# A change to a kernel

A Trainium2 kernel in Tile for eight cores. Each change is traced through the code before it is run; then its result is given, and at the end why.

## The inputs

From the reference program:

~~~python
D_MODEL = 2048
BATCH = 1
SEQ = 256
DEPTH = 2
D_CONV = D_MODEL // 2
CONV_WIDTH = 31
D_POOL = D_MODEL // 2
POOL_WINDOWS = (2, 4, 8, 16)
POOL_GROUP = D_POOL // len(POOL_WINDOWS)
D_SHORT = D_MODEL
SHORT_WIDTH = 3
D_FF = -(-8 * D_MODEL // (3 * 256)) * 256
N_EVEN = (DEPTH + 1) // 2
N_ODD = DEPTH // 2
EPS = 1e-6
kernel_name = 'hybrid_conformer_pool_shortconv_block'
_drawn_inputs = setup_float32
def setup_float32(seed: int = 0) -> dict:
    key = jax.random.key(0)
    ks = jax.random.split(key, 20)
    d = D_MODEL
    x = jax.random.normal(ks[0], (BATCH, SEQ, d), jnp.float32)
    mix_norm_e = 1.0 + 0.02 * jax.random.normal(ks[1], (N_EVEN, d), jnp.float32)
    w_in_e = _normal(ks[2], (N_EVEN, d, 2 * D_CONV + D_POOL), d)
    conv_w_e = _normal(ks[3], (N_EVEN, CONV_WIDTH, D_CONV), CONV_WIDTH)
    conv_b_e = 0.02 * jax.random.normal(ks[4], (N_EVEN, D_CONV), jnp.float32)
    ln_g_e = 1.0 + 0.02 * jax.random.normal(ks[5], (N_EVEN, D_CONV), jnp.float32)
    ln_b_e = 0.02 * jax.random.normal(ks[6], (N_EVEN, D_CONV), jnp.float32)
    w_pool_e = _normal(ks[7], (N_EVEN, len(POOL_WINDOWS), POOL_GROUP, POOL_GROUP), POOL_GROUP)
    pool_scale_e = 1.0 + 0.02 * jax.random.normal(ks[8], (N_EVEN, D_POOL), jnp.float32)
    w_out_e = _normal(ks[9], (N_EVEN, D_CONV + D_POOL, d), D_CONV + D_POOL)
    mix_norm_o = 1.0 + 0.02 * jax.random.normal(ks[10], (N_ODD, d), jnp.float32)
    w_in_o = _normal(ks[11], (N_ODD, d, 3 * D_SHORT), d)
    conv_w_o = _normal(ks[12], (N_ODD, SHORT_WIDTH, D_SHORT), SHORT_WIDTH)
    w_out_o = _normal(ks[13], (N_ODD, D_SHORT, d), D_SHORT)
    ffn_norm = 1.0 + 0.02 * jax.random.normal(ks[14], (DEPTH, d), jnp.float32)
    w_gate = _normal(ks[15], (DEPTH, d, D_FF), d)
    w_up = _normal(ks[16], (DEPTH, d, D_FF), d)
    w_down = _normal(ks[17], (DEPTH, D_FF, d), D_FF)
    final_norm = 1.0 + 0.02 * jax.random.normal(ks[18], (d,), jnp.float32)
    return {'x': x, 'mix_norm_e': mix_norm_e, 'w_in_e': w_in_e, 'conv_w_e': conv_w_e,
            'conv_b_e': conv_b_e, 'ln_g_e': ln_g_e, 'ln_b_e': ln_b_e, 'w_pool_e': w_pool_e,
            'pool_scale_e': pool_scale_e, 'w_out_e': w_out_e, 'mix_norm_o': mix_norm_o,
            'w_in_o': w_in_o, 'conv_w_o': conv_w_o, 'w_out_o': w_out_o, 'ffn_norm': ffn_norm,
            'w_gate': w_gate, 'w_up': w_up, 'w_down': w_down, 'final_norm': final_norm}
def setup_float32(seed=0):
    import zlib
    import numpy as np
    out = dict(_drawn_inputs(seed))
    spreads = {}
    factors = {'mix_norm_e': 2.921,
     'ln_g_e': 19.951,
     'ln_b_e': 21.259,
     'pool_scale_e': 4.055,
     'mix_norm_o': 2.696,
     'ffn_norm': 2.831,
     'final_norm': 8.082,
     'conv_b_e': 4.981}
    for name, (base, spread) in spreads.items():
        noise = np.random.default_rng([zlib.crc32(name.encode()), seed]).standard_normal(out[name].shape)
        drawn = base * np.exp(spread * noise) if base else spread * noise
        out[name] = __import__('jax').numpy.asarray(drawn.astype(out[name].dtype))
    for name, factor in factors.items():
        out[name] = (out[name] * factor).astype(out[name].dtype)
    return out
def setup_inputs():
    return {k: jnp.asarray(v).astype(jnp.bfloat16) for k, v in setup_float32(0).items()}
~~~

## The kernel

This version passes the check below. Parts that the changes do not touch are left out, as marked.

~~~python
import numpy as np
import concourse.bass as bass
from concourse import mybir
from concourse.libnrt import PhysicalAddress, get_dma_mask_from_physical, logical_to_physical_core_id
BF = mybir.dt.bfloat16
F32 = mybir.dt.float32
ALU = mybir.AluOpType
ACT = mybir.ActivationFunctionType
S8 = ("core_a", "core_b", "hbm")
P8 = ("core_b", "hbm", "core_a")
T = 128
EPS = 1e-6
def input_shard_spec():
    return {
        "x": (None, None, "core_a"),
        "mix_norm_e": (None, "core_a"),
        "w_in_e": (None, "core_a", None),
        "conv_w_e": (None, None, P8),
        "conv_b_e": (None, P8),
        "ln_g_e": (None, P8),
        "ln_b_e": (None, P8),
        "w_pool_e": (None, ("core_b", "hbm"), None, "core_a"),
# ... lines 23 to 33 left out
def _bands():
    t = np.arange(256)
    out = np.zeros((8, 128, 2, 256), np.float32)
    for r in range(8):
        w = (2, 4, 8, 16)[r % 4]
        cnt = np.minimum(t + 1, w).astype(np.float32)
        src, dst = t[:, None], t[None, :]
        b = ((src <= dst) & (src > dst - w)) / cnt[None, :] - (src == dst)
        out[r] = b.reshape(2, 128, 256).transpose(1, 0, 2)
    return out
def kernel(tc, ins, outs):
# ... lines 45 to 53 left out
    def rsqrt(pool, y, x, shape):
        t = pool.tile(shape, F32, name=f"rsq{shape[1]}")
        nc.vector.tensor_scalar(y.bitcast(I32), x.bitcast(I32), -0.5, float(0x5F376908), op0=ALU.mult, op1=ALU.add)
        for c in (1.5008789, 1.5000006):
            nc.vector.scalar_tensor_tensor(t[:], y, -0.5, y, op0=ALU.mult, op1=ALU.mult)
            nc.vector.tensor_tensor(t[:], t[:], x, op=ALU.mult)
            nc.vector.scalar_tensor_tensor(y, t[:], c, y, op0=ALU.add, op1=ALU.mult)
    loads = []
    window = [1 << 20]
    def wload(o, i, after=None):
        ins_ = nc.sync.dma_start(out=o, in_=i)
        if after is not None:
            tc.add_manual_dep(
                ins_.ins,
                after.ins.name,
                mybir.DependencyInfo(mybir.DependencyClass.Sync, mybir.DependencyReason.DATA),
                reason="hold weight loads behind an exchange",
            )
        size = 2 * int(np.prod(o.shape))
        ahead = size
        for prev, psize in reversed(loads):
            ahead += psize
            if ahead > window[0] + psize:
                tc.add_manual_dep(
                    ins_.ins,
                    prev.ins.name,
                    mybir.DependencyInfo(mybir.DependencyClass.Sync, mybir.DependencyReason.DATA),
                    reason="pace weight loads",
                )
                break
        loads.append((ins_, size))
        return ins_
    with (
        tc.sbuf_pool(name="keep", bufs=1) as keep,
        tc.sbuf_pool(name="tmp", bufs=2) as tmp,
        tc.psum_pool(name="psA", bufs=4) as psA,
        tc.psum_pool(name="psB", bufs=2) as psB,
        tc.psum_pool(name="psC", bufs=2) as psC,
    ):
        ident = keep.tile([128, 128], BF, name="ident")
        identf = keep.tile([128, 128], F32, name="identf")
        ones = keep.tile([128, 128], BF, name="ones")
        onesf = keep.tile([128, 128], F32, name="onesf")
        colw = keep.tile([128, 2], BF, name="colw")
        mhalf = keep.tile([128, 1], F32, name="mhalf")
        epst = keep.tile([128, 1], F32, name="epst")
        spinw = keep.tile([128, 128], BF, name="spinw")
        warm = keep.tile([128, 1], F32, name="warm")
        vec1 = keep.tile([128, 8], F32, name="vec1")
        vrow1 = keep.tile([8, 128], BF, name="vrow1")
        junk2 = keep.tile([128, 2], F32, name="junk2")
        veca = keep.tile([128, 31], F32, name="veca")
        vrowa = keep.tile([31, 128], BF, name="vrowa")
        NV = 16
        vrow = keep.tile([NV, 128], BF, name="vrow")
        vec = keep.tile([128, NV], F32, name="vec")
        gfin = keep.tile([128, 256], BF, name="gfin")
        h = [keep.tile([128, 2, T], F32, name=f"h{s}") for s in range(2)]
        hg = [keep.tile([128, 2, T], F32, name=f"hg{s}") for s in range(2)]
        htok = [hg[s][:].rearrange("p j t -> p (j t)") for s in range(2)]
        statr = [keep.tile([128, 8, 3], F32, name=f"statr{s}") for s in range(2)]
        pr = [keep.tile([128, 8, T], BF, name=f"pr{s}") for s in range(2)]
        ar = [keep.tile([128, 8, T], BF, name=f"ar{s}") for s in range(2)]
        hr = [[keep.tile([128, 8, 2 * T], BF, name=f"hr0_{s}") for s in range(2)],
              [keep.tile([128, 8, 2 * T + 2], BF, name=f"hr1_{s}") for s in range(2)]]
        hr.append(hr[0])
        sr = [[keep.tile([128, T], BF, name=f"sr{l}_{s}") for s in range(2)] for l in range(3)]
        fsr = [keep.tile([128, 8, 2], F32, name=f"fsr{s}") for s in range(2)]
        g0r = [keep.tile([128, 8, 3 * T], BF, name=f"g0r{s}") for s in range(2)]
        g1r = [keep.tile([128, 8, 2 * T], BF, name=f"g1r{s}") for s in range(2)]
        ghr = [keep.tile([128, 4, T], BF, name=f"ghr{s}") for s in range(2)]
        yr = [[pr[s], ar[s]] for s in range(2)]
        fr = hr[1]
        ssr = [keep.tile([128, 8, 1], F32, name=f"ssr{s}") for s in range(2)]
        swr = [keep.tile([128, 2 * T], BF, name="swr0"), keep.tile([128, 2 * T + 512], BF, name="swr1")]
        shared = [*ssr, *swr, *statr, *pr, *ar, *hr[0], *hr[1], *sr[0], *sr[1], *sr[2], *g0r, *g1r, *ghr, *fsr]
        gu0 = keep.tile([128, 16, 2, 384], BF, name="gu0")
        gu1 = keep.tile([128, 16, 2, 320], BF, name="gu1")
        wd = keep.tile([128, 8, 5, 256], BF, name="wd")
        wdh = keep.tile([128, 4, 256], BF, name="wdh")
        wo_e = keep.tile([128, 16, 256], BF, name="wo_e")
        sem_at = [0]
        NSEM = 34
        with tc.collective(
            replica_groups=[list(range(8))], shared_outs=[t[:] for t in shared], sems=NSEM
        ) as cc, tc.manual_schedule(engines={mybir.EngineType.PE, mybir.EngineType.Pool, mybir.EngineType.DVE, mybir.EngineType.Activation, mybir.EngineType.SP}):
            held = {}
            def swap(dst, src):
                sem = cc.sems[sem_at[0]]
                sem_at[0] += 1
                counts = set()
                for arm in tc.SwitchCoreId([mybir.EngineType.Pool], n=512):
                    to = PhysicalAddress.from_phys(
                        logical_to_physical_core_id(arm.logical ^ 4, arm.node_id_4, trn_type="TRN2"), node_id=arm.node_id_4
                    )
                    mask = get_dma_mask_from_physical(arm.pa.phys, to.phys)
                    cc.remote_dma(dst, src, remote_sem=sem, pid=to.pnc, routing_id=to.rid, dma_engine_mask=mask)
                    counts.add(bin(mask).count("1"))
                (n,) = counts
                cc.wait_inc(sem, n, acquire=[dst])
            def bcast(dst, src, pattern, hold=None, flush=True, **kw):
                key = hold if hold is not None else "one"
                if key not in held:
                    held[key] = [cc.sems[sem_at[0]], 0, []]
                    sem_at[0] += 1
                g = held[key]
                g[1] += cc.remote_dma_broadcast_einops(dst, src, remote_sem=g[0], repeat=pattern, **kw)
                g[2].append(dst)
                if flush:
                    cc.wait_inc(g[0], g[1], acquire=g[2])
                    del held[key]
            with tc.sbuf_pool(name="early", bufs=1) as early:
                xt = [early.tile([128, 1024], BF, name=f"xt{s}") for s in range(2)]
                xT = [early.tile([128, 8, T], BF, name=f"xT{s}") for s in range(2)]
                diag = early.tile([128, 31, 128], BF, name="diag")
                wgv = early.tile([128, 8, 2, 256], BF, name="wgv")
                wb = early.tile([128, 8, 256], BF, name="wb")
                wp = early.tile([128, 2, 128], BF, name="wp")
                band = early.tile([128, 2, 256], BF, name="band")
                aext = early.tile([128, 30 + 256], BF, name="aext")
                bt = [early.tile([128, 256], BF, name=f"bt{s}") for s in range(2)]
                x2 = ins["x"][0]
                win = ins["w_in_e"][0]
                def winsec(base):
                    return win[:, bass.ds((pid % 4) * 256 + base, 256)].rearrange("(k p) c -> p k c", p=128)
                sc, gp = nc.scalar, nc.gpsimd
                sc.dma_start(out=xt[0][:], in_=x2[0:128, :])
                sc.dma_start(out=ident[:], in_=ident_d[:])
                sc.dma_start(out=vrow1[:], in_=ins["mix_norm_e"][0].rearrange("(a b) -> a b", b=128))
                sc.dma_start(out=vrowa[:], in_=ins["conv_w_e"][0])
                nc.vector.memset(spinw[:], 0.0)
                nc.vector.memset(mhalf[:], -0.5)
                nc.vector.memset(epst[:], EPS)
                nc.vector.memset(warm[:], 0.0)
                half = v_pid // 4
                nc.vector.memset(junk2[:, bass.ds(half, 1)], 0.0)
                nc.vector.memset(junk2[:, bass.ds(1 - half, 1)], 0.0)
                sc.activation(warm[:], warm[:], ACT.Sigmoid)
                for k0 in (0, 4):
                    for i, base in enumerate((1024, 0)):
                        wload(wgv[:, k0:k0 + 4, i, :], winsec(base)[:, k0:k0 + 4, :])
                wload(xt[1][:], x2[128:256, :])
                window[0] = 704 << 10
                for k0 in (0, 4):
                    wload(wb[:, k0:k0 + 4, :], winsec(2048)[:, k0:k0 + 4, :])
                sy = nc.sync
                sy.dma_start(out=vrow[0:1, :], in_=ins["conv_b_e"][:])
                sy.dma_start(out=vrow[1:2, :], in_=ins["ln_g_e"][:])
                sy.dma_start(out=vrow[2:3, :], in_=ins["ln_b_e"][:])
                sy.dma_start(out=vrow[3:4, :], in_=ins["pool_scale_e"][:])
                sy.dma_start(out=vrow[4:8, :], in_=ins["ffn_norm"].rearrange("l (a b) -> (l a) b", b=128))
                sy.dma_start(out=vrow[8:10, :], in_=ins["mix_norm_o"][0].rearrange("(a b) -> a b", b=128))
                sy.dma_start(out=vrow[10:16, :], in_=ins["conv_w_o"][0].rearrange("k (a b) -> (k a) b", b=128))
                wload(band[:], bands[bass.ds(pid, 1)].rearrange("o p s t -> (o p) s t"))
                wload(wp[:], ins["w_pool_e"][0, 0].rearrange("(p i) c -> p i c", i=2))
                window[0] = 704 << 10
                woe = ins["w_out_e"][0].rearrange("(k p) c -> p k c", p=128)
                for k0 in (8, 12, 0, 4):
                    wload(wo_e[:, k0:k0 + 4, :], woe[:, k0:k0 + 4, :])
                KS = [*range(0, 16, 2), *range(1, 16, 2)]
                CHUNKS = ((0, 4), (4, 8), (8, 12), (12, 14), (14, 16))
                def kslice(k0, k1):
                    return slice(KS[k0], KS[k1 - 1] + 1, 2)
                def pieces(chunks):
                    return [(k, min(k + 2, k1)) for k0, k1 in chunks for k in range(k0, k1, 2)]
                def load_g0(l, chunks=CHUNKS, after=None):
                    g_ = ins["w_gate"][l].rearrange("(k p) c -> p k c", p=128)
                    u_ = ins["w_up"][l].rearrange("(k p) c -> p k c", p=128)
                    for k0, k1 in pieces(chunks):
                        ks = kslice(k0, k1)
                        wload(gu0[:, ks, 0, :], g_[:, ks, 0:384], after)
                        wload(gu0[:, ks, 1, :], u_[:, ks, 0:384], after)
                def load_g1(l, chunks, after=None):
                    g_ = ins["w_gate"][l].rearrange("(k p) c -> p k c", p=128)
                    u_ = ins["w_up"][l].rearrange("(k p) c -> p k c", p=128)
                    for k0, k1 in pieces(chunks):
                        ks = kslice(k0, k1)
                        wload(gu1[:, ks, 0, :], g_[:, ks, 384:704], after)
                        wload(gu1[:, ks, 1, :], u_[:, ks, 384:704], after)
                def load_d(l, after=None):
                    d_ = ins["w_down"][l]
                    dh = d_.rearrange("(r q) c -> r q c", q=704)[:, 640:704, :]
                    for a in range(4):
                        wload(wdh[:, a, :], dh[:, 16 * a:16 * a + 16, :], after)
                    for r in range(8):
                        if l == 1 and r == 5:
                            window[0] = 3 << 19
                        for t0, t1 in ((0, 3), (3, 5)):
                            wload(wd[:, r, t0:t1, :], d_[704 * r + 128 * t0:704 * r + 128 * t1, :].rearrange("(t p) c -> p t c", p=128), after)
                window[0] = 1 << 20
                load_g0(0, CHUNKS[:1])
                window[0] = 704 << 10
                load_g0(0, CHUNKS[1:])
                load_g1(0, CHUNKS)
                window[0] = 1 << 20
                load_d(0)
                window[0] = 704 << 10
                nc.gpsimd.memset(onesf[:], 1.0)
                nc.gpsimd.memset(ones[:], 1.0)
                nc.gpsimd.memset(aext[:, 0:30], 0.0)
                nc.gpsimd.memset(colw[:, 0:1], 1.0 / 1024)
                nc.gpsimd.memset(colw[:, 1:2], -1.0 / 1024)
                wps = psC.tile([128, 128], F32, name="wps", tag="C")
                def spin(n):
                    for _ in range(n):
                        nc.tensor.matmul(wps[:], spinw[:], spinw[:], start=True, stop=True)
                nc.tensor.matmul(wps[:, 0:64], spinw[:], spinw[:, bass.ds((pe_pid % 4) * 16, 64)], start=True, stop=True)
                spin(20)
                ssqs = [early.tile([128, 1], F32, name=f"ssq{s}") for s in range(2)]
                rcol = [None, None]
                rrow = [None, None]
                def xsq(s):
                    junk = tmp.tile([128, 1024], BF, name="junk")
                    nc.scalar.activation(junk[:], xt[s][:], ACT.Square, accum_out=ssqs[s][:])
                    bcast(ssr[s][:], ssqs[s][:], "R p f -> S p R f")
                def xtrans(s, px, k0, k1):
                    for k in range(k0, k1):
                        nc.tensor.transpose(px[:, k - k0, :], xt[s][:, 128 * k:128 * k + 128], ident[:])
                def xevac_v(s, px, at, k0, k1):
                    g_ = vec1[:, k0:k1].unsqueeze(2).to_broadcast([128, k1 - k0, T])
                    nc.vector.tensor_tensor(xT[s][:, k0:k1, :], px[:, k0 - at:k1 - at, :], g_, op=ALU.mult)
                def xevac_s(s, px, at, k0, k1):
                    for k in range(k0, k1):
                        nc.scalar.mul(xT[s][:, k, :], px[:, k - at, :], vec1[:, k:k + 1])
                def xpose(s):
                    pa_ = psA.tile([128, 6, T], BF, name="pxa", tag="A")
                    pb_ = psA.tile([128, 2, T], BF, name="pxb", tag="A")
                    xtrans(s, pa_, 0, 6)
                    xtrans(s, pb_, 6, 8)
                    xevac_v(s, pa_, 0, 0, 2)
                    xevac_v(s, pa_, 0, 2, 6)
                    xevac_s(s, pb_, 6, 6, 8)
                def rfac(s):
                    t_ = tmp.tile([128, 1], F32, name="rst")
                    nc.vector.reduce_sum(t_[:], ssr[s][:], axis=mybir.AxisListType.XY)
                    nc.vector.tensor_scalar(t_[:], t_[:], 1.0 / 8192, EPS, op0=ALU.mult, op1=ALU.add)
                    rcol[s] = early.tile([128, 1], F32, name=f"rcol{s}")
                    nc.gpsimd.tensor_tensor(rcol[s][:], t_[:], mhalf[:], op=ALU.pow)
                def rfac2(s):
                    dr = tmp.tile([128, 128], F32, name="dr")
                    nc.vector.tensor_scalar(dr[:], identf[:], rcol[s][:, 0:1], None, op0=ALU.mult)
                    pr_ = psC.tile([128, T], F32, name="prr", tag="C")
                    nc.tensor.matmul(pr_[:], onesf[:], dr[:], start=True, stop=True)
                    rrow[s] = early.tile([128, T], F32, name=f"rrow{s}")
                    nc.vector.tensor_copy(rrow[s][:], pr_[:])
                def diags(ks, eng):
                    for k in ks:
                        if eng is nc.scalar:
                            eng.mul(diag[:, k, :], ident[:], veca[:, k:k + 1])
                        else:
                            eng.tensor_scalar(diag[:, k, :], ident[:], veca[:, k:k + 1], None, op0=ALU.mult)
                def xown():
                    pxo = psC.tile([128, 2, 2, T], BF, name="pxo", tag="C")
                    for s in range(2):
                        for j in range(2):
                            nc.tensor.transpose(pxo[:, s, j, :], xt[s][:, bass.ds((pe_pid % 4) * 256 + 128 * j, 128)], ident[:])
                    for s in range(2):
                        nc.scalar.copy(h[s][:], pxo[:, s])
                def xgain():
                    for s in range(2):
                        for j in range(2):
                            nc.vector.tensor_scalar(hg[s][:, j, :], h[s][:, j, :], gv[:, j:j + 1], None, op0=ALU.mult)
                swp = [early.tile([128, 2 * T], BF, name="swp0"), early.tile([128, 2 * T + 512], BF, name="swp1")]
                def gateval(s, pgv):
                    for q in range(2):
                        for i in range(2):
                            for k in range(4 * q, 4 * q + 4):
                                for c in range(2):
                                    nc.tensor.matmul(pgv[:, c, i, :], wgv[:, k, i, 128 * c:128 * c + 128], xT[s][:, k, :], start=k == 0 and i == 0 and c == 0, stop=k == 7 and i == 1 and c == 1)
                def gv_send(s, pgv):
                    nc.vector.tensor_copy(swp[s][:, 0:2 * T], pgv[:, bass.ds(1 - half, 1)].rearrange("p o i t -> p (o i t)"))
                def gv_own(s, pgv):
                    o_ = tmp.tile([128, 2, T], F32, name="gvo")
                    nc.vector.tensor_copy(o_[:].rearrange("p i t -> p (i t)"), pgv[:, bass.ds(half, 1)].rearrange("p o i t -> p (o i t)"))
                    return o_
                def glu(s, o_):
                    sg = tmp.tile([128, T], F32, name="sg")
                    for i in range(2):
                        nc.vector.tensor_tensor(o_[:, i, :], o_[:, i, :], swr[s][:, T * i:T * i + T], op=ALU.add)
                        nc.vector.tensor_tensor(o_[:, i, :], o_[:, i, :], rrow[s][:], op=ALU.mult)
                        if i == 0:
                            nc.scalar.activation(sg[:], o_[:, 0, :], ACT.Sigmoid)
                    nc.vector.tensor_tensor(aext[:, 30 + T * s:30 + T * s + T], o_[:, 1, :], sg[:], op=ALU.mult)
                ac = [early.tile([128, T], F32, name=f"ac{s}") for s in range(2)]
                st = [[early.tile([128, T], BF, name=f"st{s}_{i}") for i in range(2)] for s in range(2)]
                lnv = [{} for s in range(2)]
                def conv(s, pc=None, k0=0, k1=31):
                    if pc is None:
                        pc = psC.tile([128, T], F32, name="pc", tag="C")
                    for k in range(k0, k1):
                        nc.tensor.matmul(pc[:], diag[:, k, :], aext[:, T * s + k:T * s + k + T], start=k == 0, stop=k == 30)
                    if k1 < 31:
                        return pc
                    nc.vector.tensor_scalar(st[s][0][:], pc[:], vec[:, 0:1], None, op0=ALU.add)
                    nc.scalar.activation(st[s][1][:], pc[:], ACT.Square, bias=vec[:, 0:1])
                    return pc
                def stats(s, pc):
                    pst = psC.tile([128, 3], F32, name="pst", tag="C")
                    nc.tensor.matmul(pst[:, 0:2], st[s][0][:], colw[:, 0:2], start=True, stop=True)
                    nc.tensor.matmul(pst[:, 2:3], st[s][1][:], colw[:, 0:1], start=True, stop=True)
                    scol = tmp.tile([128, 3], F32, name="scol")
                    nc.vector.tensor_copy(scol[:], pst[:])
                    bcast(statr[s][:], scol[:], "R p f -> S p R f")
                    nc.vector.tensor_scalar(ac[s][:], pc[:], vec[:, 0:1], None, op0=ALU.add)
                def b_proj(s):
                    pb = psB.tile([128, 256], F32, name="pb", tag="B")
                    for k in range(8):
                        nc.tensor.matmul(pb[:], xT[s][:, k, :], wb[:, k, :], start=k == 0, stop=k == 7)
                    nc.scalar.mul(swp[1][:, 2 * T + 256 * s:2 * T + 256 * s + 256], pb[:], rcol[s][:, 0:1])
                def b_sum(s):
                    b_ = slice(2 * T + 256 * s, 2 * T + 256 * s + 256)
                    nc.vector.tensor_tensor(bt[s][:], swp[1][:, b_], swr[1][:, b_], op=ALU.add)
                def pool_a(s):
                    pp = psB.tile([128, 2, T], F32, name="pp", tag="B")
                    for i in range(2):
                        for s2 in range(s + 1):
                            nc.tensor.matmul(pp[:, i, :], bt[s2][:, i::2], band[:, s2, T * s:T * s + T], start=s2 == 0, stop=s2 == s)
                    pl = tmp.tile([128, 2, T], BF, name="pl")
                    nc.scalar.copy(pl[:], pp[:])
                    return pl
                def pool_b(s, pl):
                    pq = psB.tile([128, T], F32, name="pq", tag="B")
                    for i in range(2):
                        nc.tensor.matmul(pq[:], wp[:, i, :], pl[:, i, :], start=i == 0, stop=i == 1)
                    po = tmp.tile([128, T], BF, name="po")
                    nc.scalar.mul(po[:], pq[:], vec[:, 3:4])
                    bcast(pr[s][:], po[:], "R p f -> S p R f")
                def ln_m(s):
                    m3 = tmp.tile([128, 3], F32, name="m3")
                    nc.vector.reduce_sum(m3[:], statr[s][:].rearrange("p r f -> p f r"), axis=mybir.AxisListType.X)
                    va = tmp.tile([128, 1], F32, name="va")
                    nc.vector.scalar_tensor_tensor(va[:], m3[:, 0:1], m3[:, 1:2], m3[:, 2:3], op0=ALU.mult, op1=ALU.add)
                    nc.vector.tensor_scalar(va[:], va[:], 0.0, EPS, op0=ALU.max, op1=ALU.add)
                    sd = tmp.tile([128, 1], F32, name="sd")
                    nc.gpsimd.tensor_tensor(sd[:], va[:], mhalf[:], op=ALU.pow)
                    return m3, sd
                def ln_d(m3, sd):
                    dl = tmp.tile([128, 2, 128], F32, name="dl")
                    nc.vector.tensor_scalar(dl[:, 0, :], identf[:], sd[:, 0:1], None, op0=ALU.mult)
                    nc.vector.tensor_scalar(dl[:, 1, :], identf[:], sd[:, 0:1], m3[:, 1:2], op0=ALU.mult, op1=ALU.mult)
                    return dl
                def ln_a(s, dl):
                    ps = psC.tile([128, 2 * T], F32, name="pls", tag="C")
                    xc = tmp.tile([128, T], F32, name="xc")
                    for i, op in enumerate((ALU.mult, ALU.add)):
                        nc.tensor.matmul(ps[:, T * i:T * i + T], onesf[:], dl[:, i, :], start=True, stop=True)
                    for i, op in enumerate((ALU.mult, ALU.add)):
                        nc.vector.tensor_tensor(xc[:], (ac[s] if i == 0 else xc)[:], ps[:, T * i:T * i + T], op=op)
                    return xc
                def ln_b(s, xc):
                    sg = tmp.tile([128, T], F32, name="sg2")
                    nc.scalar.activation(sg[:], xc[:], ACT.Sigmoid, scale=vec[:, 1:2], bias=vec[:, 2:3])
                    y = tmp.tile([128, T], F32, name="y")
                    nc.vector.tensor_scalar(y[:], xc[:], vec[:, 1:2], vec[:, 2:3], op0=ALU.mult, op1=ALU.add)
                    ao = tmp.tile([128, T], BF, name="ao")
                    nc.vector.tensor_tensor(ao[:], y[:], sg[:], op=ALU.mult)
                    bcast(ar[s][:], ao[:], "R p f -> S p R f")
                vps1 = psC.tile([128, 8], BF, name="vps1", tag="C")
                nc.tensor.transpose(vps1[:], vrow1[:], ident[0:8, 0:8])
                nc.vector.tensor_copy(vec1[:], vps1[:])
                xsq(0)
                xpose(0)
                vpsa = psC.tile([128, 31], BF, name="vpsa", tag="C")
                nc.tensor.transpose(vpsa[:], vrowa[:], ident[0:31, 0:31])
                nc.vector.tensor_copy(veca[:], vpsa[:])
                nc.gpsimd.tensor_copy(identf[:], ident[:])
                for t_ in (*sr[0], *sr[1], *sr[2]):
                    nc.gpsimd.memset(t_[:], 0.0)
                rfac(0)
                diags(range(0, 5), nc.vector)
                diags((7, 8, 10, 11), nc.scalar)
                diags((6, 9), nc.gpsimd)
                pgv0 = psB.tile([128, 2, 2, T], F32, name="pgv", tag="B")
                gateval(0, pgv0)
                rfac2(0)
                gv_send(0, pgv0)
                swap(swr[0][:], swp[0][:])
                own0 = gv_own(0, pgv0)
                xsq(1)
                xpose(1)
                diags((12, 15, 18, 21), nc.gpsimd)
                pgv1 = psB.tile([128, 2, 2, T], F32, name="pgv", tag="B")
                gateval(1, pgv1)
                glu(0, own0)
                diags((13, 16, 19, 22, 25, 28), nc.scalar)
                diags((5, 14, 17, 20, 23, 24, 26, 27, 29, 30), nc.vector)
                rfac(1)
                vps = psC.tile([128, NV], BF, name="vps", tag="C")
                nc.tensor.transpose(vps[:], vrow[:], ident[0:NV, 0:NV])
                nc.vector.tensor_copy(vec[:], vps[:])
                xown()
                pc0 = conv(0)
                stats(0, pc0)
                b_proj(0)
                gv_send(1, pgv1)
                b_proj(1)
                swap(swr[1][:], swp[1][:])
                sq2048 = float(np.sqrt(2048.0))
                gv = keep.tile([128, 6], F32, name="gv")
                nc.vector.tensor_scalar(gv[:], vec[:, 4:10], sq2048, None, op0=ALU.mult)
                own1 = gv_own(1, pgv1)
                rfac2(1)
                lnm0 = ln_m(0)
                lnd0 = ln_d(*lnm0)
                b_sum(0)
                pl0 = pool_a(0)
                xc0 = ln_a(0, lnd0)
                pool_b(0, pl0)
                ln_b(0, xc0)
                glu(1, own1)
                b_sum(1)
                xgain()
                GC = (0, 4, 2)
                sent = [None]
                def resid(s, po, l, split=False, mid=None):
                    hb = tmp.tile([128, 2, T], BF, name="hb")
                    for j in range(2):
                        p_ = po[j][:] if split else po[:, j, :]
                        sent[0] = nc.vector.scalar_tensor_tensor(hb[:, j, :], p_, gv[:, GC[l] + j:GC[l] + j + 1], hg[s][:, j, :], op0=ALU.mult, op1=ALU.add)
                        if split:
                            bcast(hr[l][s][:, :, T * j:T * j + T], hb[:, j, :], "R p f -> S p R f", hold=None if s == 0 else "hb", flush=s == 0 or j == 1)
                    if mid is not None:
                        mid()
                    if split:
                        for j in range(2):
                            nc.vector.tensor_tensor(h[s][:, j, :], h[s][:, j, :], po[j][:], op=ALU.add)
                    else:
                        bcast(hr[l][s][:, :, 0:2 * T], hb[:].rearrange("p j t -> p (j t)"), "R p f -> S p R f")
                        nc.vector.tensor_tensor(h[s][:], h[s][:], po[:], op=ALU.add)
                    hq = tmp.tile([128, 2, T], BF, name="hq", tag="hq")
                    nc.scalar.activation(hq[:], h[s][:], ACT.Square)
                    def send():
                        pss = psC.tile([128, T], F32, name="pss", tag="C")
                        for j in range(2):
                            nc.tensor.matmul(pss[:], ones[:], hq[:, j, :], start=j == 0, stop=j == 1)
                        srow = tmp.tile([1, 2 * T], BF, name="srow2")
                        nc.vector.tensor_copy(srow[:, 0:T], pss[0:1, :])
                        nc.vector.tensor_tensor(srow[:, T:2 * T], pss[0:1, :], srow[:, 0:T], op=ALU.subtract)
                        bcast(sr[l][s][0:16, :], srow[:], "R p (i f) -> S (i R p) f", sizes={"i": 2})
                        if l < 2:
                            for j in range(2):
                                nc.vector.tensor_scalar(hg[s][:, j, :], h[s][:, j, :], gv[:, GC[l + 1] + j:GC[l + 1] + j + 1], None, op0=ALU.mult)
                    return send
                def rnorm(l, s):
                    pr_ = psC.tile([128, T], F32, name="prn", tag="C")
                    nc.tensor.matmul(pr_[:], ones[:], sr[l][s][:], start=True, stop=True)
                    R = tmp.tile([128, T], F32, name="R")
                    vs = tmp.tile([128, T], F32, name="vs")
                    nc.vector.tensor_scalar(vs[:], pr_[:], 2048 * EPS, None, op0=ALU.add)
                    rsqrt(tmp, R[:], vs[:], [128, T])
                    return R
                def hk(l, s, k):
                    return hr[l][s][:, k // 2, T * (k % 2):T * (k % 2) + T]
                def bc3(R, n):
                    return R[:].unsqueeze(1).to_broadcast([128, n, T])
                def gu_group0(l, s, mid):
                    pg = psA.tile([128, 3, T], F32, name="pg0", tag="A")
                    pu = psA.tile([128, 3, T], F32, name="pu0", tag="A")
                    for q, (k0, k1) in enumerate(CHUNKS):
                        for i, ps in enumerate((pg, pu)):
                            for m in range(3):
                                for k in KS[k0:k1]:
                                    nc.tensor.matmul(ps[:, m, :], gu0[:, k, i, 128 * m:128 * m + 128], hk(l, s, k), start=k == 0 and m == 0, stop=k == 15 and m == 2)
                        for f in mid.get(q, ()):
                            f()
                    R = Rs[s]
                    gr = tmp.tile([128, 3, T], BF, name="gr")
                    nc.vector.tensor_tensor(gr[:], pg[:], bc3(R, 3), op=ALU.mult)
                    nc.scalar.activation(gr[:], gr[:], ACT.Silu)
                    ur = tmp.tile([128, 3, T], BF, name="ur")
# ... lines 524 to 526 left out
                def gu_group1(l, s, R, mid={}):
                    pg = psA.tile([128, 3, T], F32, name="pg1", tag="A")
                    pu = psA.tile([128, 2, T], F32, name="pu1", tag="A")
                    for q, (k0, k1) in enumerate(CHUNKS):
                        for i, ps in enumerate((pg, pu)):
                            for m in range(2):
                                for k in KS[k0:k1]:
                                    nc.tensor.matmul(ps[:, m, :], gu1[:, k, i, 128 * m:128 * m + 128], hk(l, s, k), start=k == 0 and m == 0, stop=i == 1 and k == 15 and m == 1)
                        for f in mid.get(q, ()):
                            f()
                    for k in range(16):
                        for i in range(2):
                            nc.tensor.matmul(pg[64 * i:64 * i + 64, 2, :], gu1[:, k, i, 256:320], hk(l, s, k), start=False, stop=k == 15)
                    ur = tmp.tile([128, 2, T], BF, name="ur1")
                    nc.vector.tensor_tensor(ur[:], pu[:], bc3(R, 2), op=ALU.mult)
                    gr = tmp.tile([128, 3, T], BF, name="gr1")
                    gh = tmp.tile([64, T], BF, name="gh")
                    uh = tmp.tile([64, T], BF, name="uh")
# ... lines 545 to 553 left out
                def ktiles(s):
                    g0 = [[(wd[:, r, t, :], g0r[s][:, r, T * t:T * t + T]) for t in range(3)] for r in range(8)]
                    g1 = [[(wd[:, r, 3 + t, :], g1r[s][:, r, T * t:T * t + T]) for t in range(2)] for r in range(8)]
                    if s == 0:
                        ks = [x for r in range(8) for x in g0[r] + g1[r]]
                    else:
                        ks = sum(g0, []) + sum(g1, [])
                    gh = [(wdh[:, a, :], ghr[s][:, a, :]) for a in range(4)]
                    return gh + ks if s == 0 else ks + gh
                Rs = [None, None]
                def mkR(l, s):
                    def f():
                        Rs[s] = rnorm(l, s)
                    return f
                def ffn_up(l, mid):
                    gu_group0(l, 0, mid)
                    gu_group0(l, 1, {1: [mkR(l, 1)]})
                    gu_group1(l, 0, Rs[0])
                    gu_group1(l, 1, Rs[1])
                pos = [[psA.tile([128, T], F32, name="poe0", tag="A") for _ in range(2)], None]
                po1 = None
                def wout_e(s, part, mid=None):
                    nonlocal po1
                    if pos[s] is None:
                        po1 = psB.tile([128, 2, T], F32, name="poe1", tag="B")
                        pos[s] = [po1[:, 0, :], po1[:, 1, :]]
                    for j in range(2):
                        if j == 1 and mid is not None:
                            mid()
                        for k in range(8):
                            if part == 0:
# ... lines 585 to 594 left out
                def mid1():
                    stats(1, pc1)
                mid1()
                pl1 = [pool_a(1)]
                snd0()
                ln1.append(ln_m(1))
                ln1.append(ln_d(*ln1[0]))
                def first():
                    pool_b(1, pl1[0])
                    ln_b(1, ln1[2])
                    nc.scalar.activation(warm[:], warm[:], ACT.Silu)
                snd1 = []
                def last():
                    wout_e(1, 1)
                    snd1.append(resid(1, po1, 0))
                gu_group0(0, 0, {1: [lambda: ln1.append(ln_a(1, ln1[1])), first, mkR(0, 0)], 3: [lambda: wout_e(1, 0)], 4: [last]})
            with tc.sbuf_pool(name="late", bufs=1, reuse_waits="tile") as late:
                wi = late.tile([128, 16, 3, 256], BF, name="wi")
                wo_o = late.tile([128, 16, 256], BF, name="wo_o")
                win_o = ins["w_in_o"][0]
                for sec in (1, 2, 0):
                    v_ = win_o[:, bass.ds(pid * 256 + 2048 * sec, 256)].rearrange("(k p) c -> p k c", p=128)
                    for q in range(4):
                        ks = slice(4 * q, 4 * q + 4)
                        wload(wi[:, ks, sec, :], v_[:, ks, :])
                woo = ins["w_out_o"][0].rearrange("(k p) c -> p k c", p=128)
                for q in range(4):
                    wload(wo_o[:, 4 * q:4 * q + 4, :], woo[:, 4 * q:4 * q + 4, :])
                gu_group1(0, 0, Rs[0], {1: [lambda: snd1[0]()]})
                gu_group0(0, 1, {2: [mkR(0, 1)]})
                gu_group1(0, 1, Rs[1])
                load_g0(1)
                snd = None
                for s in range(2):
                    po = psB.tile([128, 2, T], F32, name="pod", tag="B")
                    ks = ktiles(s)
                    for j in range(2):
                        for i, (w_, a_) in enumerate(ks):
                            nc.tensor.matmul(po[:, j, :], w_[:, 128 * j:128 * j + 128], a_, start=i == 0, stop=i == len(ks) - 1)
                        if j == 0 and snd is not None:
                            snd()
                    snd = resid(s, po, 1)
                cv = late.tile([128, 2, 2 + 256], F32, name="cv")
                nc.vector.memset(cv[:, :, 0:2], 0.0)
                def sec(s, n, js, ps, at=0):
                    for j in js:
                        for k in range(16):
                            nc.tensor.matmul(ps[:, j - at, :], wi[:, k, n, 128 * j:128 * j + 128], hk(1, s, k), start=k == 0, stop=k == 15)
                def conv_a(s, pv_, cr):
                    o0 = 2 + T * s
                    cys = []
                    for j in range(2):
                        nc.vector.tensor_tensor(cv[:, j, o0:o0 + T], pv_[j][:, 0, :], cr[:, j, :], op=ALU.mult)
                        cy = tmp.tile([128, T], F32, name="cy")
                        nc.scalar.mul(cy[:], cv[:, j, o0 - 2:o0 - 2 + T], vec[:, 10 + j:11 + j])
                        cys.append(cy)
                    return cys
                def conv_b(s, cys, R):
                    o0 = 2 + T * s
                    for tap in (1, 2):
                        for j, cy in enumerate(cys):
                            w_ = vec[:, 10 + 2 * tap + j:11 + 2 * tap + j]
                            nc.vector.scalar_tensor_tensor(cy[:], cv[:, j, o0 - 2 + tap:o0 - 2 + tap + T], w_, cy[:], op0=ALU.mult, op1=ALU.add)
                    for cy in cys:
                        nc.vector.tensor_tensor(cy[:], cy[:], R[:], op=ALU.mult)
                def wout_o(s, mid=None):
                    po = [psB.tile([128, T], F32, name="poo", tag="B") for _ in range(2)]
                    for j in range(2):
                        for k in range(16):
                            nc.tensor.matmul(po[j][:], wo_o[:, k, 128 * j:128 * j + 128], yr[s][k % 2][:, k // 2, :], start=k == 0, stop=k == 15)
                    return resid(s, po, 2, split=True, mid=mid)
                snd_o = [None, None]
                for s in range(2):
                    pcc = psA.tile([128, 2, T], F32, name="pcc", tag="A")
                    pv_ = [psA.tile([128, 1, T], F32, name="pvv", tag="A") for _ in range(2)]
                    sec(s, 1, (0,), pcc)
                    R = rnorm(1, s)
                    sec(s, 1, (1,), pcc)
                    R2 = tmp.tile([128, T], F32, name="R2")
                    nc.vector.tensor_tensor(R2[:], R[:], R[:], op=ALU.mult)
                    cr = tmp.tile([128, 2, T], F32, name="cr", tag="cr")
# ... lines 676 to 681 left out
                    if s == 1:
                        snd_o[0] = wout_o(0, lambda: conv_b(s, cy, R))
                    else:
                        conv_b(s, cy, R)
                    pb_ = [psA.tile([128, 1, T], F32, name="pbb0", tag="A"), psA.tile([128, 1, T], F32, name="pbb1", tag="A")]
                    yb = tmp.tile([128, 2, T], BF, name="yb")
# ... lines 688 to 691 left out
                def totok(s):
                    pt = psC.tile([128, 256], F32, name="pt", tag="C")
                    for j in range(2):
                        nc.tensor.transpose(pt[:, 128 * j:128 * j + 128], h[s][:, j, :], identf[:])
                    nc.scalar.copy(htok[s], pt[:])
# ... lines 697 to 701 left out
                def wout_1():
                    snd_o[1] = wout_o(1)
                ffn_up(2, {0: [snd_o[0]], 1: [wout_1], 2: [mkR(2, 0)], 3: [lambda: (snd_o[1](), totok(1))]})
                nc.scalar.activation(warm[:], warm[:], ACT.Sqrt)
                def finish(s, engs):
                    tot = tmp.tile([128, 1], F32, name="tot")
                    nc.vector.reduce_sum(tot[:], fsr[s][:], axis=mybir.AxisListType.XY)
                    nc.scalar.activation(tot[:], tot[:], ACT.Sqrt, scale=1.0 / 2048, bias=epst[:, 0:1])
                    tr = tmp.tile([128, 1], F32, name="tr")
# ... lines 711 to 718 left out
                for s in range(2):
                    ks = ktiles(s)
                    fs = tmp.tile([128, 2], F32, name="fs")
                    css = (slice(0, 128), slice(128, 256)) if s == 0 else (slice(0, 176), slice(176, 256))
                    pfs = [psB.tile([128, cs.stop - cs.start], F32, name="pf", tag="B") for cs in css]
                    parts = ((0, 34), (34, 44)) if s == 0 else ((0, 44),)
                    for k0, k1 in parts:
                        for c, cs in enumerate(css):
                            for i in range(k0, k1):
                                w_, a_ = ks[i]
                                nc.tensor.matmul(pfs[c][:], a_, w_[:, cs], start=i == 0, stop=i == len(ks) - 1)
# ... lines 730 to 735 left out
                            fin = tmp.tile([128, w], F32, name="fin", tag="cr")
                            nc.vector.tensor_tensor(fin[:], pf[:], htok[s][:, cs], op=ALU.add)
                            fq = tmp.tile([128, w], BF, name="fq", tag="hq")
                            nc.scalar.activation(fq[:], fin[:], ACT.Square, accum_out=fs[:, c:c + 1])
                            pay = tmp.tile([128, w], BF, name="pay")
# ... lines 741 to 746 left out
~~~

## The check

Each version is built for the chip and then run in the instruction-level simulator with its race detector on. The run must end, and the outputs must be finite and agree with the reference within bounds. A version can fail by a data race, a semaphore race, a deadlock, NaN or inf, wrong values, a read of memory that it has not written, or a refusal by the build. The simulator fills memory that was never written with NaN and refuses most reads of bytes that still belong to an earlier tile. Tile gives a tile its slot at its first write; tiles of one tag take their slots in the order in which the code first writes them, while other ready work may be reordered; a deadlock over slots is found when the kernel is built.

## Change 1, to the kernel above

~~~diff
--- before.py
+++ after.py
@@ -194,8 +194,6 @@
                         wload(wgv[:, k0:k0 + 4, i, :], winsec(base)[:, k0:k0 + 4, :])
                 wload(xt[1][:], x2[128:256, :])
                 window[0] = 704 << 10
-                for k0 in (0, 4):
-                    wload(wb[:, k0:k0 + 4, :], winsec(2048)[:, k0:k0 + 4, :])
                 sy = nc.sync
                 sy.dma_start(out=vrow[0:1, :], in_=ins["conv_b_e"][:])
                 sy.dma_start(out=vrow[1:2, :], in_=ins["ln_g_e"][:])
@@ -204,6 +202,8 @@
                 sy.dma_start(out=vrow[4:8, :], in_=ins["ffn_norm"].rearrange("l (a b) -> (l a) b", b=128))
                 sy.dma_start(out=vrow[8:10, :], in_=ins["mix_norm_o"][0].rearrange("(a b) -> a b", b=128))
                 sy.dma_start(out=vrow[10:16, :], in_=ins["conv_w_o"][0].rearrange("k (a b) -> (k a) b", b=128))
+                for k0 in (0, 4):
+                    wload(wb[:, k0:k0 + 4, :], winsec(2048)[:, k0:k0 + 4, :])
                 wload(band[:], bands[bass.ds(pid, 1)].rearrange("o p s t -> (o p) s t"))
                 wload(wp[:], ins["w_pool_e"][0, 0].rearrange("(p i) c -> p i c", i=2))
                 window[0] = 704 << 10
@@ -254,11 +254,13 @@
                 nc.gpsimd.memset(colw[:, 0:1], 1.0 / 1024)
                 nc.gpsimd.memset(colw[:, 1:2], -1.0 / 1024)
                 wps = psC.tile([128, 128], F32, name="wps", tag="C")
-                def spin(n):
+                def spin(n, wps=wps):
+                    if wps is None:
+                        wps = psA.tile([128, 128], F32, name="wps2", tag="A")
                     for _ in range(n):
                         nc.tensor.matmul(wps[:], spinw[:], spinw[:], start=True, stop=True)
                 nc.tensor.matmul(wps[:, 0:64], spinw[:], spinw[:, bass.ds((pe_pid % 4) * 16, 64)], start=True, stop=True)
-                spin(20)
+                spin(10)
                 ssqs = [early.tile([128, 1], F32, name=f"ssq{s}") for s in range(2)]
                 rcol = [None, None]
                 rrow = [None, None]
@@ -275,11 +277,13 @@
                 def xevac_s(s, px, at, k0, k1):
                     for k in range(k0, k1):
                         nc.scalar.mul(xT[s][:, k, :], px[:, k - at, :], vec1[:, k:k + 1])
-                def xpose(s):
+                def xpose(s, mid=None):
                     pa_ = psA.tile([128, 6, T], BF, name="pxa", tag="A")
                     pb_ = psA.tile([128, 2, T], BF, name="pxb", tag="A")
                     xtrans(s, pa_, 0, 6)
                     xtrans(s, pb_, 6, 8)
+                    if mid is not None:
+                        mid()
                     xevac_v(s, pa_, 0, 0, 2)
                     xevac_v(s, pa_, 0, 2, 6)
                     xevac_s(s, pb_, 6, 6, 8)
@@ -400,11 +404,13 @@
                     for i, op in enumerate((ALU.mult, ALU.add)):
                         nc.vector.tensor_tensor(xc[:], (ac[s] if i == 0 else xc)[:], ps[:, T * i:T * i + T], op=op)
                     return xc
-                def ln_b(s, xc):
+                def ln_b(s, xc, mid=None):
                     sg = tmp.tile([128, T], F32, name="sg2")
                     nc.scalar.activation(sg[:], xc[:], ACT.Sigmoid, scale=vec[:, 1:2], bias=vec[:, 2:3])
                     y = tmp.tile([128, T], F32, name="y")
                     nc.vector.tensor_scalar(y[:], xc[:], vec[:, 1:2], vec[:, 2:3], op0=ALU.mult, op1=ALU.add)
+                    if mid is not None:
+                        mid()
                     ao = tmp.tile([128, T], BF, name="ao")
                     nc.vector.tensor_tensor(ao[:], y[:], sg[:], op=ALU.mult)
                     bcast(ar[s][:], ao[:], "R p f -> S p R f")
@@ -425,12 +431,11 @@
                 diags((6, 9), nc.gpsimd)
                 pgv0 = psB.tile([128, 2, 2, T], F32, name="pgv", tag="B")
                 gateval(0, pgv0)
-                rfac2(0)
                 gv_send(0, pgv0)
                 swap(swr[0][:], swp[0][:])
+                xsq(1)
+                xpose(1, lambda: rfac2(0))
                 own0 = gv_own(0, pgv0)
-                xsq(1)
-                xpose(1)
                 diags((12, 15, 18, 21), nc.gpsimd)
                 pgv1 = psB.tile([128, 2, 2, T], F32, name="pgv", tag="B")
                 gateval(1, pgv1)
@@ -441,25 +446,27 @@
                 vps = psC.tile([128, NV], BF, name="vps", tag="C")
                 nc.tensor.transpose(vps[:], vrow[:], ident[0:NV, 0:NV])
                 nc.vector.tensor_copy(vec[:], vps[:])
-                xown()
+                gv_send(1, pgv1)
                 pc0 = conv(0)
+                b_proj(0)
                 stats(0, pc0)
-                b_proj(0)
-                gv_send(1, pgv1)
                 b_proj(1)
                 swap(swr[1][:], swp[1][:])
+                xown()
+                lnm0 = ln_m(0)
                 sq2048 = float(np.sqrt(2048.0))
                 gv = keep.tile([128, 6], F32, name="gv")
                 nc.vector.tensor_scalar(gv[:], vec[:, 4:10], sq2048, None, op0=ALU.mult)
                 own1 = gv_own(1, pgv1)
                 rfac2(1)
-                lnm0 = ln_m(0)
                 lnd0 = ln_d(*lnm0)
-                b_sum(0)
+                xc0 = ln_a(0, lnd0)
+                spin(6, None)
+                ln_b(0, xc0, lambda: b_sum(0))
                 pl0 = pool_a(0)
-                xc0 = ln_a(0, lnd0)
+                spin(6, None)
                 pool_b(0, pl0)
-                ln_b(0, xc0)
+                spin(6, None)
                 glu(1, own1)
                 b_sum(1)
                 xgain()
~~~

### Trace

1. Hunks in order.
   - H1/H2: the two `wload(wb...)` calls move after the seven `vrow` loads, on the same SP queue.
   - H3: `spin(n, wps=wps)` may allocate a psA tile "wps2" of tag "A", [128,128] F32. The start-up call becomes `spin(10)`.
   - H4: `xpose` takes `mid`, run between transposes and evacuations.
   - H5: `ln_b` takes `mid`, run between `y` and `ao`.
   - H6: `rfac2(0)` moves into `xpose(1)`. `gv_own(0)` moves after `xpose(1)`.
   - H7: `gv_send(1)` moves before `conv(0)`, `b_proj(0)` before `stats(0)`, `xown` after `swap(1)`, `ln_m(0)` earlier, `ln_a(0)` and `ln_b(0)` before `pool_a(0)`. `b_sum(0)` runs inside `ln_b(0)`. Three `spin(6, None)` are added.

2. H1: is `wb` still written before its first read, and does pacing change? Only `wload` appends to `loads`, and the `vrow` loads use `sy.dma_start`. The list order is still wgv x4, xt[1], wb x2, band. `window[0] = 704 << 10` is set before both places. Each wb piece has the same predecessor as before, always an earlier DMA in SP order. The readers are `b_proj`'s matmuls, far later, through the same tile. The `vrow` rows now arrive no later. Closed.

3. H3: is the name bound properly? The default is evaluated at the `def`, one line after `wps = psC.tile(...)`, so `spin(10)` writes the psC tile. With `None`, the local becomes a new psA tile before the loop. All six matmuls write 128 columns, 512 bytes in one bank, `start=True, stop=True`. The operands are `spinw`, BF16 in SBUF, memset to 0.0 at the top. The output is fp32 in PSUM, TensorE's legal target. Nothing reads wps2, so its content reaches no result.

4. Can the three wps2 tiles block slots of tag A (4 bufs)? Tag A's first writes run: pxa(0), pxb(0), pxa(1), pxb(1), wps2 x3, then poe0 x2, pg0, pu0. The first four take the four slots. The first wps2 waits for evacuation of pxa(0) or pxb(0), which DVE and ACT did before `gateval(0)` could finish. The next two take the other of these slots and that of pxa(1) (DVE) or pxb(1) (ACT), all evacuated before `gateval(1)` could finish, which precedes on PE. Each wps2 is released by its own sixth matmul. poe0 and pg0 then wait only on past PE, DVE or ACT work. No cycle over tag A. The bank hand-over from reader to PE is the slot release, so no unordered access arises there either.

5. H4/H6: does `rfac2(0)` inside `xpose(1)` stall? PE order: gateval(0), eight transposes, prr matmul, gateval(1). DVE order: gv_send(0), `dr`, copy to `rrow[0]`, xevac(1) twice, gv_own(0), glu(0). `dr` needs `identf` (Pool) and `rcol[0]` (Pool pow of `rfac(0)`), both issued before `swap(0)`. The prr matmul needs `dr` and a psC slot. Tag C holds wps, vps1, vpsa, prr: wps ended on PE, and vps1 and vpsa were copied by DVE earlier. The transposes need psA slots 3 and 4, untouched until then. DVE's copy waits for a PE instruction that waits for nothing later. `glu(0)` reads `rrow[0][:]`, and the Python list entry is filled by the lambda before. Fine.

6. Does late `gv_own(0)` hold psB? Tag B (2 bufs): pgv0, pgv1, pb0, pb1, pp0, pq0. pgv1 takes the second slot. pb0 needs pgv0 released by `gv_own(0)`, on DVE after xevac(1) and before `glu(0)`. xevac(1) needs only the PE transposes, before gateval(1). No loop.

7. pb1 is the sharper case: its first write precedes `gv_own(1)` in code, and DVE now has `ln_m(0)` ahead of `gv_own(1)`. Suppose the worse assignment, pb1 taking pgv1's slot. Then PE's b_proj(1) waits for DVE: st, scol, ac, ln_m(0), gv, gv_own(1).
   - `ln_m(0)` reads `statr[0]`, filled by the `stats(0)` broadcast, on Pool before `swap(1)`, fed by pst matmuls that precede b_proj(1) on PE.
   - `swap(1)` on Pool waits for the ACT product of pb1, but only `sd` of `ln_m(0)` follows it on Pool. DVE first needs `sd` in `ln_d`, after `gv_own(1)`.

   The chain ends, on every core alike. With the other assignment pb1 waits only for ACT's multiply of pb0. No deadlock.

8. Tag C (2 bufs) after vps: pc0, pst0, pxo, prr1, pls0. pc0 is held until `ac[0]`'s add, pst0 until `scol`. Both are on DVE and need only conv, Square and pst. pxo then takes a slot freed by those. ACT order is Square, pb0 mul, pb1 mul, two pxo copies, then sg2, so the copies are not behind anything needing pxo's slot. prr1 is released by DVE's copy to `rrow[1]`, before `ln_d`. pls0 waits for that or for the pxo copies. It resolves.

9. `swp[1]`: who fills the payload before `swap(1)`? Columns 0:256 come from `gv_send(1)` on DVE, 256:512 and 512:768 from `b_proj(0)` and `b_proj(1)` on ACT, all before the swap in code. All 2T+512 = 768 columns are written. `rcol[0]` and `rcol[1]` come from `rfac` calls before. Complete.

10. Does the moved `xown` still supply `h`? Its copies write `h[s]` from pxo. The first reader is `xgain`, still after. `gv`, also read there, is written before. `xt` still belongs to the open early pool. Closed by `xgain()` at the end of the hunk.

11. H5/H7: `ln_b(0)` with `b_sum(0)`. DVE: xc, y, b_sum, ao. `b_sum(0)` waits for `swr[1]`, received by `swap(1)`, which needs nothing from ao on any core. Pool: swap(1), sd, ar[0] broadcast, pr[0] broadcast. ao does not depend on the pool branch, while `pool_a(0)` needs `bt[0]` from b_sum. ACT: sg2, pl copy, po mul. PE: pls, spins, pp, spins, pq, spins. Each engine goes forward in the same direction.

12. Semaphores: `sem_at` advances once per swap and per flushed bcast. The counts are unchanged, so NSEM = 34 still covers. Only ar[0] and pr[0] exchange their indices, identically on all cores, and each has its own semaphore and destination. No shared wait arises.

13. tmp rotation: `gvo` has two tiles for two bufs, `m3` and `sd` live until `ln_d(0)`, and `xc` lives only until `y` and sg2 are written. `pow` stays on Pool with SBUF operands. No new operand touches PSUM from Pool.

14. The left-out lines of `wout_e`, and those after it, are unchanged and add no evidence. No fault was found. The riskiest new access is DVE's `ln_m(0)` ahead of `gv_own(1)` while pb1 may need pgv1's bank. It is closed by `stats(0, pc0)` standing before `b_proj(1)` and `swap(1)`. The arithmetic is unchanged, so the forecast is that the version will pass.

Verdict before the run: it passes the check (chance of passing: 91 in 100).

### Result

The version passed the check.

## Why change 1 passed

A near version deadlocked:

~~~text
concourse.bass_interp.DeadlockException: Deadlock detected!
Tile pst_1033 (needed by I-1034, InstMatmult from kernel.py::354) is waiting for a slot of tag 'C' of pool 'psC' (bufs=2); all of that tag's slots are held by pc_989, wps_277.
If the tiles on a line above must be live at the same time, raise bufs= for their tag or give some of them another tag.
Core 0, ins I-1035, InstMatmult from kernel.py::355 deadlocked waiting for instruction I-1034, InstMatmult from kernel.py::354 to start in instruction I-1035
Core 0, ins I-1037, InstTensorCopy from kernel.py::357 deadlocked waiting for instruction I-1035, InstMatmult from kernel.py::355 to complete in instruction I-1037
[cut]
~~~

From that version to this one:

~~~diff
--- before.py
+++ after.py
@@ -255,5 +255,7 @@
                 nc.gpsimd.memset(colw[:, 1:2], -1.0 / 1024)
                 wps = psC.tile([128, 128], F32, name="wps", tag="C")
-                def spin(n):
+                def spin(n, wps=wps):
+                    if wps is None:
+                        wps = psA.tile([128, 128], F32, name="wps2", tag="A")
                     for _ in range(n):
                         nc.tensor.matmul(wps[:], spinw[:], spinw[:], start=True, stop=True)
@@ -460,10 +462,10 @@
                 lnd0 = ln_d(*lnm0)
                 xc0 = ln_a(0, lnd0)
-                spin(6)
+                spin(6, None)
                 ln_b(0, xc0, lambda: b_sum(0))
                 pl0 = pool_a(0)
-                spin(6)
+                spin(6, None)
                 pool_b(0, pl0)
-                spin(6)
+                spin(6, None)
                 glu(1, own1)
                 b_sum(1)
~~~

The version could most easily have broken on tag "C" of `psC`, which has 2 slots. The three late spins sit behind `pst` in PE order. Had they written `wps`, that tile would stay live from start-up to the third late spin.

The keeping line is `wps = psA.tile([128, 128], F32, name="wps2", tag="A")`, reached through `spin(6, None)`. With it, the last writer of `wps` is `spin(10)`, so its slot is free long before `conv(0)`.

The near version called `spin(6)` and wrote the start-up `wps`. Its message shows the result: `pst_1033` waits while `pc_989` and `wps_277` hold both slots. `pc0` is released only by the `ac[s]` add, which follows `nc.vector.tensor_copy(scol[:], pst[:])` on DVE. That copy is I-1037 in the message, waiting for I-1035, a `pst` matmul. `wps` is released only by spins that follow the `pst` matmuls on PE. Both releases stand behind the tile that needs the slot, under `tc.manual_schedule` covering PE and DVE.

The rule is in the message and the stated slot rule: a tag's live tiles cannot exceed `bufs`. The build finds this, so no program reaches a chip. In tag "A" all four earlier tiles are evacuated before the late spins.

The trace in hindsight. The forecast was right. Steps 3 and 4 decided it: `None` moves the spins to psA, whose slots are already drained. Step 5 notes "wps ended on PE", and step 8 lists the "C" tiles without `wps`, but no step says that a late spin on `wps` would starve `pst`. Step 14 names `ln_m(0)` ahead of `gv_own(1)` as the riskiest place instead, so the real risk is closed only in passing. The pass settles the slot doubts of steps 4, 6, 7 and 8 for the build, though not which slot pb1 took in step 7. Step 12's "NSEM = 34 still covers" rests partly on left-out lines, which the change does not touch.

To carry over. When filler matmuls are added later in a kernel, check which tile they write: reusing an early PSUM tile keeps its slot until the last of them. Count that tag's live tiles against `bufs` at each first write in between, with releases queued behind it on PE and DVE.
